# A change to a kernel

A Trainium2 kernel in raw Bass. Each change is traced through the code before it is run; then its result is given, and at the end why.

## The inputs

From the reference program:

~~~python
D_MODEL = 1024
BATCH = 1
SEQ = 1024
DEPTH = 1
HEAD_DIM = 64
N_HEADS_DIL = D_MODEL // (2 * HEAD_DIM)
N_HEADS_NA = D_MODEL // (2 * HEAD_DIM)
WIDTH_DIL = N_HEADS_DIL * HEAD_DIM
WIDTH_NA = N_HEADS_NA * HEAD_DIM
MIX_WIDTH = WIDTH_DIL + WIDTH_NA
DIL_PATTERNS = ((128, 1), (512, 4), (2048, 16))
DIL_BLOCK = 64
GRID_W = 64
NA_WIN_ROWS = 8
NA_WIN_COLS = 16
NA_Q_ROWS = 4
NA_Q_COLS = 16
NA_K_COLS = 32
N_GROUPS = 4
EXPERTS_PER_GROUP = 4
N_EXPERTS = N_GROUPS * EXPERTS_PER_GROUP
TOP_K_EXPERT = 2
D_EXPERT = 256
RMS_EPS = 1e-6
NEG_INF = -1e30
D_MIX = D_MODEL
EPS = 1e-6
GLA_HEADS = 4
GLA_DV_TOTAL = D_MIX // 2
GLA_DK_TOTAL = GLA_DV_TOTAL // 2
GLA_DK = GLA_DK_TOTAL // GLA_HEADS
GLA_DV = GLA_DV_TOTAL // GLA_HEADS
GLA_LOW_RANK = 16
GLA_GATE_NORM = 16.0
GLA_CHUNK = 64
S5_WIDTH = D_MIX // 4
S5_GROUP = 16
S5_GROUPS = S5_WIDTH // S5_GROUP
S5_STATE = 64
S5_DT_MIN = 1e-3
S5_DT_MAX = 1e-1
RG_WIDTH = D_MIX // 4
RG_HEADS = 4
RG_HEAD_DIM = RG_WIDTH // RG_HEADS
def setup_inputs(seed=0):
    out = dict(first_inputs(seed))
    for name, value in second_inputs(seed + 1).items():
        if name != "x":
            out[name + "_2"] = value
    return out
def setup_inputs(seed=0):
    import zlib
    import numpy as np
    out = dict(_drawn_inputs(seed))
    spreads = {}
    factors = {'b_group': 5.342,
     'b_router': 3.451,
     's5_lambda_re_2': 200.0,
     's5_lambda_im_2': 34.92,
     's5_log_dt_2': 30.344,
     's5_c_re_2': 21.416,
     's5_b_re_2': 8.0,
     's5_b_im_2': 8.0,
     's5_c_im_2': 8.0}
    for name, (base, spread) in spreads.items():
        noise = np.random.default_rng([zlib.crc32(name.encode()), seed]).standard_normal(out[name].shape)
        drawn = base * np.exp(spread * noise) if base else spread * noise
        out[name] = __import__('jax').numpy.asarray(drawn.astype(out[name].dtype))
    for name, factor in factors.items():
        out[name] = (out[name] * factor).astype(out[name].dtype)
    return out
~~~

## The kernel

This version passes the check below. Parts that the changes do not touch are left out, as marked.

~~~python
import concourse.bass as bass
from concourse import mybir
from contextlib import ExitStack
import numpy as np
P = 128
S = 1024
D = 1024
NT = D // P
HALF = 512
DH = 64
NH = 16
# ... lines 12 to 18 stand in the diff
F_EXP = 256
NBLK = 2 * S // P + N_EXP - 1
XPG = 6
XBUF = 3
FF = 22
CH = 64
# ... lines 25 to 37 left out
    _at += _n
NCOL = _at
def key_tiles(h, i):
# ... lines 41 to 47 stand in the diff
    y_slots = nc.dram_tensor("y_slots", (NBLK * P, D), f32, kind="Internal").ap()
    ctx = ExitStack()
    with ctx:
        def sb(name, shape, dt=f32):
            return ctx.enter_context(nc.sbuf_tensor(name, shape, dt))
        def sem(name):
# ... lines 54 to 61 stand in the diff
        sp4 = sb("sp4", [P, 2])
        epsc = sb("epsc", [P, 1])
        negm = sb("negm", [P, 4])
# ... lines 65 to 67 left out
        PS = [ctx.enter_context(nc.psum_tensor(f"ps{i}", [P, S], f32)) for i in range(SLOTS)]
        def par(name, c=0, n=1):
            return cst[:, PCOLS[name] + c:PCOLS[name] + c + n]
        def mat(name, c=0, n=P):
            return cst[:, MCOLS[name] + c:MCOLS[name] + c + n]
        ones, ident = mat("ones"), mat("ident")
        mix_ones = ones
        w_loaded = [sem(f"w_loaded{i}") for i in range(RING)]
        mm_done = sem("mm_done")
# ... lines 77 to 80 left out
        s5_loaded = sem("s5_loaded")
# ... lines 82 to 89 left out
        xT_ready, up_ready, hT_ready, y_ready, ysum_ready = (
            sem("xT_ready"), sem("up_ready"), sem("hT_ready"), sem("y_ready"), sem("ysum_ready"))
        ysum_added = sem("ysum_added")
        out_stored = sem("out_stored")
        sq_ready, sq_used, std_ready, normed = sem("sq_ready"), sem("sq_used"), sem("std_ready"), sem("normed")
        eps_set = sem("eps_set")
        qkv_ready = sem("qkv_ready")
        scores_ready, exp_done, probs_ready, pT_ready, heads_done = (
            sem("scores_ready"), sem("exp_done"), sem("probs_ready"), sem("pT_ready"), sem("heads_done"))
        h_ready = sem("h_ready")
        gdiff_ready, gexp_done, tdiff_ready, texp_done = (
# ... lines 101 to 106 stand in the diff
            sem("s5b_ready"), sem("s5bT_ready"), sem("s5x_ready"), sem("s5y_ready"), sem("s5g_ready"), sem("s5s_ready"), sem("s5_ready"))
        s5in_ready, gk_biased, gexps_used, decay_ready, gk_abs, gk_exp, gk_ln, bc_ready, gexps, gprods, klT_ready, state_ready, intra_ready, o_ready, gsilu, gla_ready = (
            sem(n) for n in ("s5in_ready", "gk_biased", "gexps_used", "decay_ready", "gk_abs", "gk_exp", "gk_ln", "bc_ready", "gexps", "gprods", "klT_ready", "state_ready",
                             "intra_ready", "o_ready", "gsilu", "gla_ready"))
        conv0_ready, conv1_ready, gelu_ready, ffact_ready = (
            sem("conv0_ready"), sem("conv1_ready"), sem("gelu_ready"), sem("ffact_ready"))
        dve_link, act_link = sem("dve_link"), sem("act_link")
        final_ready = sem("final_ready")
# ... lines 115 to 117 left out
        U_IN, U_OUT, U_IN2 = 0, 24, 32
# ... lines 119 to 122 left out
        def take(k):
            at[0] += k
            return at[0] - k
        norms = []
        sq_base = [0]
        emptied = {}
        def done(n):
            return n + 1 - sum(c["use"] < n for c in norms)
        def add_norm(src, gain, dst, scratch, tiles, use):
            norms.append(dict(src=src, gain=gain, dst=dst, scratch=scratch, tiles=tiles, use=use, sq0=sq_base[0],
                              index=len(norms)))
            sq_base[0] += tiles
            emptied[use] = (std_ready, len(norms))
# ... lines 136 to 142 stand in the diff
        NU = NH * NT
        use_s, use_t, use_o = {}, {}, {}
        for t in range(NU + LAG_O):
# ... lines 146 to 153 left out
        P_OUT = take(8)
        n_ffn = add_norm(Hp, "norm_ffn", Bp, Wp[10:13], 8, take(1))
# ... lines 156 to 159 left out
        for t in range(NBLK + 2):
            for lag, of in ((0, use_x), (1, use_g), (2, use_y), (1, use_h)):
                if 0 <= t - lag < NBLK:
                    of[t - lag] = take(1)
# ... lines 164 to 175 stand in the diff
        P_KV = take(8)
        P_SC = take(4)
        P_O = []
# ... lines 179 to 191 left out
        emptied[P_ROUTE], emptied[P_RANK] = (gdiff_ready, 1), (rank_read, 1)
# ... lines 193 to 195 left out
        for m in range(8):
            emptied[P_OUT + m] = (h_ready, m + 1)
            emptied[P_XTM + m] = (xtm_ready, m + 1)
            emptied[P_YSUM + m] = (ysum_ready, m + 1)
# ... lines 200 to 228 stand in the diff
              "w2": (368, 8), "t4": (376, 32), "v4b": (408, 32), "c4": (440, 32), "tm": (472, 8), "gs": (480, 8),
              "t5": (488, 32), "nblk": (520, 16), "ends": (536, 16), "start": (552, 16), "fe": (568, NBLK), "fq": (600, NBLK),
# ... lines 231 to 245 left out
        @block.sync
        def _(sp):
# ... lines 248 to 255 stand in the diff
                        sp.wait_ge(blocks_done, sp.value_load(R("ends_i")[0:1, e - XBUF:e - XBUF + 1].bitcast(i32), min_val=1, max_val=NBLK + 1))
                    sp.dma_start(xw[:, (e % XBUF) * XPG * S:(e % XBUF + 1) * XPG * S], w_moe[e]).then_inc(expert_dma[e % XBUF], 16)
                    if e >= 1:
                        sp.wait_ge(expert_dma[(e - 1) % XBUF], 16 * ((e - 1) // XBUF + 1))
                        sp.sem_inc(expert_loaded, 1)
                sp.wait_ge(expert_dma[(N_EXP - 1) % XBUF], 16 * ((N_EXP - 1) // XBUF + 1))
                sp.sem_inc(expert_loaded, 1)
            for i in range(4):
                sp.dma_start(hT[:, 2 * i:2 * i + 2, :], xT[:, 2 * i:2 * i + 2, :]).then_inc(x_loaded[i], 16)
# ... lines 265 to 276 left out
            for t in range(NT):
                sp.wait_ge(final_ready, t + 1)
                sp.dma_start(out[:, t, :], hT[:, t, :]).then_inc(out_stored, 16)
            sp.wait_ge(out_stored, 16 * NT)
        STRIPS = [hT[:, 0:2, :].rearrange("p a b -> p (a b)")[:, 0:STRIP],
                  hT[:, 2:4, :].rearrange("p a b -> p (a b)")[:, 0:STRIP]]
        SB = [hT[:, 4, :], hT[:, 5, :], W[:, 24, :]]
        PT = [hT[:, 6, :], hT[:, 7, :]]
        @block.gpsimd
# ... lines 286 to 292 stand in the diff
                    pool.dma_start(STRIPS[h % 2], dil_strip[h]).then_inc(strip_loaded[h % 2], 16)
                else:
                    pool.dma_start(STRIPS[h % 2][:, 0:NF + NI], na_strip[h - 8]).then_inc(strip_loaded[h % 2], 16)
            pool.wait_ge(heads_done, NU)
            pool.dma_start(hT[:], xT).then_inc(x_again, 16)
# ... lines 298 to 311 left out
            pool.wait_ge(mm_done, done(use_y[NBLK - 1]))
            for tt in range(NT):
                for r, name in enumerate(("p1i", "p2i")):
                    k = (2 * tt + r) % 4
                    if tt >= 2:
# ... lines 317 to 325 stand in the diff
                if n >= SLOTS:
                    pe.wait_ge(*emptied[n - SLOTS])
                return PS[n % SLOTS]
            def unit(u):
                pe.wait_ge(w_loaded[u % RING], 16 * (u // RING + 1))
                return ring[:, u % RING, :]
            def column_tile(u, n, rhs, kt=NT):
                ps, w = slot(n), unit(u)
                for half in range(2):
                    for k in range(kt):
                        mm = pe.matmul(ps[:, half * HALF:(half + 1) * HALF], w[:, k * P:(k + 1) * P],
# ... lines 337 to 354 stand in the diff
                    pe.wait_ge(sq_ready, c["sq0"] + t + 1)
                    for half in range(2):
                        mm = pe.matmul(ps[:, half * HALF:(half + 1) * HALF], ones,
                                       c["scratch"][t % 2][:, half * HALF:(half + 1) * HALF],
                                       start=(t == 0), stop=(t == c["tiles"] - 1))
                    mm.then_inc(sq_used, 1)
            pe.wait_ge(cst_loaded, 16)
            norm(n_mix)
# ... lines 363 to 380 stand in the diff
                pe.wait_ge(probs_ready, u + 1)
                ps = slot(use_t[u])
                for j in range(k1 - k0):
                    mm = pe.transpose(ps[:, j * P:(j + 1) * P], SB[u % 3][:, j * P:(j + 1) * P], ident)
                mm.then_inc(mm_done, 1)
            def mix(u):
                h = u // NT
                k0, k1 = key_tiles(h, u % NT)
# ... lines 389 to 459 left out
            for tt in range(NT):
                pe.wait_ge(ysum_added, tt + 1)
                ps = slot(P_YSUM + tt)
                for k in range(NT):
                    mm = pe.transpose(ps[:, k * P:(k + 1) * P], YG[(2 * tt + 1) % 4][:, k * P:(k + 1) * P], ident)
                mm.then_inc(mm_done, 1)
# ... lines 466 to 521 stand in the diff
                for half in range(2):
                    for k in range(2):
# ... lines 524 to 535 stand in the diff
                ps = slot(P_KLT + m)
                for tt in range(NT):
                    mm = pe.transpose(ps[:, tt * P:(tt + 1) * P], Wp[PG_K + m][:, tt * P:(tt + 1) * P], ident)
                mm.then_inc(mm_done, 1)
            vv = W[:, PG_V:PG_V + 4, :].rearrange("p a (b c) -> p (a b) c", c=HALF)
            for m in range(2):
                pe.wait_ge(klT_ready, m + 1)
                for q4 in range(4):
                    ps = slot(P_KV + 4 * m + q4)
                    for j in range(4):
                        n = 4 * q4 + j
                        r0, tt = (n % 2) * CH, n // 2
# ... lines 548 to 597 left out
        def _(act):
            links = [0]
            def link(ins):
                links[0] += 1
                ins.then_inc(act_link, 1)
                act.wait_ge(act_link, links[0])
            def norm(c, gate=None):
                for t in range(c["tiles"]):
                    if gate is not None:
                        gate(t)
                    if c["sq0"] + t >= 2:
                        act.wait_ge(sq_used, c["sq0"] + t - 1)
                    act.activation(c["scratch"][t % 2], c["src"][t], ACT.Square).then_inc(sq_ready, 1)
                act.wait_ge(sq_used, c["sq0"] + c["tiles"])
                if c["index"]:
                    act.wait_ge(normed, c["index"])
                act.activation(c["scratch"][2], PS[c["use"] % SLOTS][:, :], ACT.Sqrt, bias=epsc[:],
                               scale=1.0 / (P * c["tiles"])).then_inc(std_ready, 1)
# ... lines 616 to 620 left out
            act.wait_ge(normed, 1)
            for m in range(24):
                n = U_QKV + m
                act.wait_ge(mm_done, done(n))
                ps = PS[n % SLOTS]
# ... lines 626 to 634 stand in the diff
                act.wait_ge(scores_ready, u + 1)
                s = SB[u % 3][:, 0:(k1 - k0) * P]
                act.activation(s, s, ACT.Exp, bias=negm[:, u % 4:u % 4 + 1], scale=-1.0,
                               accum_out=den[:, u % 4:u % 4 + 1]).then_inc(exp_done, 1)
            def copy_pT(u):
                k0, k1 = key_tiles(u // NT, u % NT)
                n = use_t[u]
                act.wait_ge(mm_done, done(n))
# ... lines 643 to 684 left out
            def moe_gate(t):
                act.wait_ge(ysum_ready, NT)
            norm(n_fin1, moe_gate)
            def fin1_gate(t):
                act.wait_ge(normed, n_fin1["index"] + 1)
            norm(n_att2, fin1_gate)
# ... lines 691 to 734 stand in the diff
            act.wait_ge(gk_abs, 2)
            link(act.activation(pair(2), pair(2), ACT.Exp, scale=-1.0))
            act.activation(pair(2), pair(2), ACT.Ln, bias=1.0).then_inc(gk_ln, 1)
# ... lines 738 to 777 left out
        def _(dve):
            links = [0]
            def link(ins):
                links[0] += 1
                ins.then_inc(dve_link, 1)
                dve.wait_ge(dve_link, links[0])
            def norm(c, last=None):
                r = c["scratch"][2]
                dve.wait_ge(std_ready, c["index"] + 1)
                link(dve.reciprocal(r, r))
                for t in range(c["tiles"]):
                    g = par(c["gain"], t + (4 if c is n_na else 0))
                    ins = dve.scalar_tensor_tensor(out=c["dst"][t], in0=c["src"][t], scalar=g, in1=r,
                                                   op0=ALU.mult, op1=ALU.mult)
                    if last is not None:
                        ins.then_inc(last, 1)
                if last is None:
                    ins.then_inc(normed, 1)
                    dve.wait_ge(normed, c["index"] + 1)
# ... lines 797 to 1068 left out
            for tt in range(NT):
# ... lines 1070 to 1076 left out
                dve.wait_ge(mm_done, done(P_YSUM + tt))
                cols = hT[:, :, tt * P:(tt + 1) * P]
                dve.tensor_tensor(cols, PS[(P_YSUM + tt) % SLOTS][:, :].rearrange("p (k n) -> p k n", n=P), cols,
# ... lines 1080 to 1088 stand in the diff
                                                   in1=y[:, s_:S], op0=ALU.mult, op1=ALU.add)
                    if s_ < 3:
                        link(ins)
# ... lines 1092 to 1183 stand in the diff
                n = P_GK + m
                dve.wait_ge(mm_done, done(n))
                x = PS[n % SLOTS][:, :]
                dve.tensor_scalar(Wp[m], x, par("gk_bias", m), None, ALU.add).then_inc(gk_biased, 1)
# ... lines 1188 to 1274 left out
    count = ((ad <= 64).astype(int) + ((d % 4 == 0) & (ad <= 256)) + (d % 16 == 0))
# ... lines 1276 to 1289 left out
    return np.ascontiguousarray(np.concatenate([full, inner], axis=2))
# ... lines 1291 to 1293 left out
def pack(i):
# ... lines 1295 to 1299 left out
    def put(name, a, cols=PCOLS):
# ... lines 1301 to 1312 left out
    put("s5_d", tiles(i["s5_d_2"][0]))
# ... lines 1314 to 1317 left out
    put("rg_ba", tiles(i["rg_b_a_2"][0]))
    put("rg_bx", tiles(i["rg_b_x_2"][0]))
    put("rg_lam", tiles(i["rg_lambda_2"][0]))
    put("rg_norm", tiles(i["rg_norm_2"][0]))
# ... lines 1322 to 1333 left out
    rg = np.zeros((P, 4, P), f)
# ... lines 1335 to 1346 left out
    cols = {"dil": [w[:, 512 * n:512 * (n + 1)] for n in range(3)], "na": [w[:, 1536 + 512 * n:1536 + 512 * (n + 1)] for n in range(3)]}
    w_in = column_units(np.concatenate([cols["dil"][0], cols["na"][0], cols["dil"][1], cols["na"][1], cols["dil"][2], cols["na"][2]], 1))
    gate, up = (np.asarray(i[n][0]).reshape(N_EXP, NT, P, F_EXP) for n in ("w_gate", "w_up"))
# ... lines 1350 to 1352 left out
    w_in2 = column_units(np.concatenate([w2[:, 1808:2064], w2[:, 2064:2320], w2[:, 1552:1808], w2[:, 0:512], w2[:, 1024:1536], w2[:, 512:1024]], 1))
    up_u = column_units(i["w_up_2"][0])
# ... lines 1355 to 1373 stand in the diff
    from concourse.bass_utils import run_bass_kernel_spmd
    nc = bacc.Bacc("TRN2", target_bir_lowering=False, num_devices=1)
    arrays = pack({k: np.asarray(v) for k, v in inputs.items()})
    args = [nc.dram_tensor(k, a.shape, mybir.dt.from_np(a.dtype), kind="ExternalInput").ap() for k, a in arrays.items()]
    args.append(nc.dram_tensor("outT", (P, NT, S), mybir.dt.float32, kind="ExternalOutput").ap())
# ... lines 1379 to 1382 left out
~~~

## The check

Each version is built for the chip and then run in the instruction-level simulator with its race detector on. The run must end, and the outputs must be finite and agree with the reference within bounds. A version can fail by a data race, a semaphore race, a deadlock, NaN or inf, wrong values, a read of memory that it has not written, or a refusal by the build. The simulator fills memory that was never written with NaN and refuses most reads of bytes that still belong to an earlier tile.

## Change 1, to the kernel above

~~~diff
--- before.py
+++ after.py
@@ -12,7 +12,7 @@
 NEG = -1e30
 EPS = 1e-6
 SLOTS = 4
-RING = 8
+RING = 4
 STRIP = 1920
 NF, NI = 7 * P, 5 * P
 N_EXP, N_GRP, EPG = 16, 4, 4
@@ -41,7 +41,7 @@
     if h < 8:
         return 0, 8
     return (max(i - 2, 0), min(i + 3, 8)) if 2 <= i <= 5 else ((0, 4) if i < 2 else (4, 8))
-def build(nc, xT, params, w_in, w_out, w_moe, w_in2, w_out2, w_up, w_down, dil_strip, na_strip, s5_mats, out):
+def build(nc, xT, params, w_in, w_out, w_moe, w_in2, w_out2, w_up, w_down, dil_strip, na_strip, s5_b, s5_c, out):
     f32, i32, u32 = mybir.dt.float32, mybir.dt.int32, mybir.dt.uint32
     ALU, ACT, AX = mybir.AluOpType, mybir.ActivationFunctionType, mybir.AxisListType
     x_slots = nc.dram_tensor("x_slots", (NBLK * P, D), f32, kind="Internal").ap()
@@ -54,8 +54,8 @@
             return ctx.enter_context(nc.semaphore(name))
         hT = sb("hT", [P, NT, S])
         ring = sb("ring", [P, RING, NT * P])
-        W = sb("work", [P, 33, S])
-        bT = W[:, 25:33, :]
+        W = sb("work", [P, 37, S])
+        bT = W[:, 29:37, :]
         cst = sb("cst", [P, NCOL])
         small = sb("small", [P, 40, 8])
         s5p = sb("s5p", [P, 26, 8])
@@ -101,6 +101,7 @@
             sem("gdiff_ready"), sem("gexp_done"), sem("tdiff_ready"), sem("texp_done"))
         silu_ready = sem("silu_ready")
         in2_ready = sem("in2_ready")
+        qz_ready, onep_ready, s5v_ready, pool_link, s5c_ready = (sem(n) for n in ("qz_ready", "onep_ready", "s5v_ready", "pool_link", "s5c_ready"))
         conv_ready, gates_ready, tanh_ready, root_ready, ggate_ready, rg_ready = (
             sem("conv_ready"), sem("gates_ready"), sem("tanh_ready"), sem("root_ready"), sem("ggate_ready"), sem("rg_ready"))
         s5b_ready, s5bT_ready, s5x_ready, s5y_ready, s5g_ready, s5s_ready, s5_ready = (
@@ -136,7 +137,7 @@
             return norms[-1]
         Hp = [hT[:, t, :] for t in range(NT)]
         Bp = [bT[:, t, :] for t in range(NT)]
-        Wp = [W[:, t, :] for t in range(25)]
+        Wp = [W[:, t, :] for t in range(29)]
         n_mix = add_norm(Hp, "norm_mix", Bp, Wp[22:25], 8, take(1))
         U_QKV = take(24)
         LAG_T, LAG_O = 2, 3
@@ -164,12 +165,23 @@
         P_YSUM = take(8)
         n_fin1 = add_norm(Hp, "norm_final", Hp, Wp[22:25], 8, take(1))
         n_att2 = add_norm(Hp, "attn_norm", Bp, Wp[22:25], 8, take(1))
-        P_IN2 = take(19)
-        P_RG = take(4)
-        n_rg = add_norm(Wp[2:4], "rg_norm", Bp[6:8], [Wp[4], Wp[5], Wp[19]], 2, take(1))
+        MAIN = [take(1) for _ in range(6)]
         P_S5T = take(2)
-        P_S5 = take(24)
+        P_RG, P_BU, P_CX = [], [], []
+        for c in range(2):
+            P_RG += [take(1), take(1)]
+            MAIN += [take(1)] if c == 0 else [take(1) for _ in range(3)]
+        for j in range(9):
+            if j < 8:
+                P_BU.append(take(2))
+            if j < 4:
+                MAIN.append(take(1))
+            if j >= 1:
+                P_CX.append(take(1))
+        MAIN += [take(1), take(1)]
         P_GLU = take(2)
+        MAIN += [take(1) for _ in range(3)]
+        n_rg = add_norm(Wp[2:4], "rg_norm", Bp[6:8], [Wp[19], Wp[20], Wp[21]], 2, take(1))
         n_s5 = add_norm(Wp[0:2], "s5_norm", Bp[4:6], [Wp[19], Wp[20], Wp[21]], 2, take(1))
         P_GK = take(2)
         P_KLT = take(2)
@@ -200,29 +212,34 @@
             emptied[P_OUT2 + m] = (h_ready, 8 + m + 1)
             emptied[P_DOWN + m] = (h_ready, 16 + m + 1)
             emptied[P_KV + m] = (state_ready, m + 1)
-            emptied[P_S5 + 3 * m] = emptied[P_S5 + 3 * m + 1] = (s5in_ready, m + 1)
-            emptied[P_S5 + 3 * m + 2] = (s5y_ready, m + 1)
+            emptied[P_BU[m]] = emptied[P_BU[m] + 1] = (s5in_ready, m + 1)
+            emptied[P_CX[m]] = (s5y_ready, m + 1)
         for m in range(19):
-            emptied[P_IN2 + m] = (in2_ready, m + 1)
+            emptied[MAIN[m]] = (in2_ready, m + 1)
         for m in range(2):
             emptied[P_S5T + m] = (s5bT_ready, m + 1)
             emptied[P_GLU + m] = (s5s_ready, m + 1)
             emptied[P_GK + m] = (gk_biased, m + 1)
             emptied[P_KLT + m] = (klT_ready, m + 1)
         for m in range(4):
-            emptied[P_RG + m] = (gates_ready, m + 1)
+            emptied[P_RG[m]] = (gates_ready, m + 1)
             emptied[P_SC + m] = (intra_ready, m + 1)
             emptied[P_O[m]] = (o_ready, m + 1)
         for j in range(FF):
             emptied[P_UP + 2 * j] = (conv1_ready, j + 1)
             emptied[P_UP + 2 * j + 1] = (ffact_ready, j + 1)
-        unit_use = [U_QKV + m for m in range(16)] + [U_QKV + 19] * 4 + [U_QKV + 23] * 4 + [P_OUT + m for m in range(8)]
-        unit_use += [P_IN2 + m for m in range(14)] + [P_IN2 + 18] * 4
+        unit_use = [U_QKV + m for m in range(24)] + [P_OUT + m for m in range(8)]
+        unit_use += MAIN[0:18]
         unit_use += [P_OUT2 + m for m in range(8)] + [P_UP + j for j in range(2 * FF)] + [P_DOWN + j // 3 for j in range(24)]
-        Mp = [Wp[0], Wp[1], Wp[18], Wp[22]]
-        PG_U, PG_RX, PG_RG, PG_Q, PG_K, PG_V, PG_G, PG_LOW = 0, 2, 4, 6, 8, 10, 14, 18
+        Mp = Wp[25:29]
+        PG_U, PG_RX, PG_RG, PG_Q, PG_K, PG_V, PG_G = 0, 2, 4, 6, 8, 10, 14
         def pair(p0):
             return W[:, p0:p0 + 2, :]
+        EC, ES, TA, TB = [Wp[19], Wp[21]], [Wp[20], Wp[22]], Wp[23], Wp[24]
+        VR, VI, QA, QB = [Wp[25], Wp[10]], [Wp[26], Wp[11]], Wp[12], Wp[13]
+        BT, YS = [Wp[27], Wp[28]], [Wp[4], Wp[5]]
+        cmat = Wp[18][:, 0:512].rearrange("p (c j n) -> p c j n", c=2, j=8)
+        QZ = [Wp[25], Wp[26]]
         block = ctx.enter_context(nc.Block())
         RV = {"L": (0, 160), "gd": (160, 32), "oh": (192, 32), "gm": (224, 8), "gw": (232, 8), "v4": (240, 32),
               "o1": (272, 32), "o2": (304, 32), "m1": (336, 8), "m2": (344, 8), "d1": (352, 8), "w1": (360, 8),
@@ -248,8 +265,10 @@
             def experts():
                 for e in range(N_EXP):
                     if e == 0:
+                        sp.wait_ge(mm_done, done(use_o[NU - 1]))
+                        sp.wait_ge(heads_done, NU)
+                    if e == 2:
                         sp.wait_ge(mm_done, done(P_RANK - 1))
-                        sp.wait_ge(normed, n_ffn["index"] + 1)
                     if e >= XBUF:
                         if e == XBUF:
                             sp.wait_ge(dispatch_ready, 1)
@@ -286,7 +305,16 @@
         def _(pool):
             pool.memset(epsc[:], EPS).then_inc(eps_set, 1)
             pool.wait_ge(normed, n_mix["index"] + 1)
+            pool.memset(QZ[0][DH:P, :], 0.0)
+            pool.memset(QZ[1][0:DH, :], 0.0)
             for h in range(NH):
+                r = slice((h % 2) * DH, (h % 2 + 1) * DH)
+                if h == 0:
+                    pool.wait_ge(qkv_ready, 8)
+                else:
+                    if h >= 2:
+                        pool.wait_ge(mm_done, done(use_s[NT * (h - 1) - 1]))
+                pool.tensor_copy(QZ[h % 2][r, :], Wp[h // 2][r, :]).then_inc(qz_ready, 1)
                 if h >= 2:
                     pool.wait_ge(scores_ready, NT * (h - 1))
                 if h < 8:
@@ -317,9 +345,25 @@
                         pool.wait_ge(ysum_ready, tt - 1)
                     pool.indirect_dma_start(YG[k], None, y_slots, bass.IndirectOffsetOnAxis(ap=R(name)[:, tt:tt + 1].bitcast(u32), axis=0),
                                             bounds_check=NBLK * P - 1, oob_is_err=True).then_inc(y_gathered[k], 16)
-            pool.wait_ge(rg_ready, 1)
-            pool.wait_ge(normed, n_rg["index"] + 1)
-            pool.dma_start(bT[:, 0:4, :], s5_mats[:, 0:4, :]).then_inc(s5_loaded, 16)
+            pool.wait_ge(ysum_ready, NT)
+            pool.dma_start(W[:, 10:12, :], s5_b).then_inc(s5_loaded, 16)
+            pool.dma_start(Wp[18][:, 0:512], s5_c).then_inc(s5_loaded, 16)
+            links = [0]
+            def link(ins):
+                links[0] += 1
+                ins.then_inc(pool_link, 1)
+                pool.wait_ge(pool_link, links[0])
+            for j in range(8):
+                vr, vi, ec, es = VR[j % 2], VI[j % 2], EC[j % 2], ES[j % 2]
+                pool.wait_ge(s5v_ready, j + 1)
+                if j >= 1:
+                    pool.wait_ge(s5x_ready, j)
+                pool.tensor_tensor(QA, vi, es, ALU.mult)
+                link(pool.tensor_tensor(QB, vr, es, ALU.mult))
+                pool.tensor_tensor(vr, vr, ec, ALU.mult)
+                link(pool.tensor_tensor(vi, vi, ec, ALU.mult))
+                pool.tensor_tensor(vr, vr, QA, ALU.subtract)
+                pool.tensor_tensor(vi, vi, QB, ALU.add).then_inc(s5x_ready, 1)
         @block.tensor
         def _(pe):
             def slot(n):
@@ -337,18 +381,13 @@
                                        rhs[k][:, half * HALF:(half + 1) * HALF], start=(k == 0), stop=(k == kt - 1))
                         if half == 1 and k == kt - 1:
                             mm.then_inc(mm_done, 1)
-            def token_major(u0, n0, lhs):
-                ws = [unit(u0 + j) for j in range(4)]
-                del ws
-                s0 = u0 % RING
+            def token_tile(u, n, lhs):
+                ps, w = slot(n), unit(u)
                 for tt in range(NT):
-                    if tt % 2 == 0:
-                        ps = slot(n0 + tt // 2)
                     for k in range(NT):
-                        mm = pe.matmul(ps[:, (tt % 2) * HALF:(tt % 2 + 1) * HALF], lhs[k][:, tt * P:(tt + 1) * P],
-                                       ring[:, s0:s0 + 4, k * P:(k + 1) * P], start=(k == 0), stop=(k == NT - 1))
-                    if tt % 2 == 1:
-                        mm.then_inc(mm_done, 1)
+                        mm = pe.matmul(ps[:, tt * P:(tt + 1) * P], lhs[k][:, tt * P:(tt + 1) * P],
+                                       w[:, k * P:(k + 1) * P], start=(k == 0), stop=(k == NT - 1))
+                mm.then_inc(mm_done, 1)
             def norm(c):
                 ps = slot(c["use"])
                 for t in range(c["tiles"]):
@@ -363,18 +402,18 @@
             pe.wait_ge(normed, n_mix["index"] + 1)
             for m in range(16):
                 column_tile(U_IN + m, U_QKV + m, Bp)
-            for g in range(2):
-                token_major(U_IN + 16 + 4 * g, U_QKV + 16 + 4 * g, Bp)
+            for m in range(16, 24):
+                token_tile(U_IN + m, U_QKV + m, Bp)
             def scores(u):
                 h, i = u // NT, u % NT
                 k0, k1 = key_tiles(h, i)
-                r0 = (h % 2) * DH
                 ps = slot(use_s[u])
-                q, k = Wp[h // 2], Wp[8 + h // 2]
+                q, k = QZ[h % 2], Wp[8 + h // 2]
+                pe.wait_ge(qz_ready, h + 1)
                 for c0 in range(k0 * P, k1 * P, HALF):
                     c1 = min(c0 + HALF, k1 * P)
-                    mm = pe.matmul(ps[:, c0 - k0 * P:c1 - k0 * P], q[r0:r0 + DH, i * P:(i + 1) * P],
-                                   k[r0:r0 + DH, c0:c1], start=True, stop=True)
+                    mm = pe.matmul(ps[:, c0 - k0 * P:c1 - k0 * P], q[:, i * P:(i + 1) * P],
+                                   k[:, c0:c1], start=True, stop=True)
                 mm.then_inc(mm_done, 1)
             def turn(u):
                 k0, k1 = key_tiles(u // NT, u % NT)
@@ -466,56 +505,62 @@
             norm(n_fin1)
             norm(n_att2)
             pe.wait_ge(normed, n_att2["index"] + 1)
-            for m in range(14):
-                column_tile(U_IN2 + m, P_IN2 + m, Bp)
-            ps = slot(P_IN2 + 14)
-            for half in range(2):
-                for k in range(NT):
-                    mm = pe.matmul(ps[0:16, half * HALF:(half + 1) * HALF], mat("low", k * 16, 16),
-                                   Bp[k][:, half * HALF:(half + 1) * HALF], start=(k == 0), stop=(k == NT - 1))
-            mm.then_inc(mm_done, 1)
-            for j in range(4):
-                unit(U_IN2 + 14 + j)
-            for tt in range(NT):
-                if tt % 2 == 0:
-                    ps = slot(P_IN2 + 15 + tt // 2)
-                for j in range(4):
-                    s0 = (U_IN2 + 14 + j) % RING
-                    c0 = (tt % 2) * HALF + j * P
-                    for k in range(NT):
-                        mm = pe.matmul(ps[:, c0:c0 + P], Bp[k][:, tt * P:(tt + 1) * P], ring[:, s0, k * P:(k + 1) * P],
-                                       start=(k == 0), stop=(k == NT - 1))
-                if tt % 2 == 1:
-                    mm.then_inc(mm_done, 1)
-            pe.wait_ge(conv_ready, 2)
-            for j in range(4):
-                ps = slot(P_RG + j)
-                for half in range(2):
-                    mm = pe.matmul(ps[:, half * HALF:(half + 1) * HALF], mat("rg", j * P),
-                                   Wp[19 + j % 2][:, half * HALF:(half + 1) * HALF], start=True, stop=True)
-                mm.then_inc(mm_done, 1)
-            norm(n_rg)
+            main = [0]
+            def project(count=1):
+                for _ in range(count):
+                    m = main[0]
+                    main[0] += 1
+                    if m < 14:
+                        column_tile(U_IN2 + m, MAIN[m], Bp)
+                    elif m < 18:
+                        token_tile(U_IN2 + m, MAIN[m], Bp)
+                    else:
+                        ps = slot(MAIN[m])
+                        for half in range(2):
+                            for k in range(NT):
+                                mm = pe.matmul(ps[0:16, half * HALF:(half + 1) * HALF], mat("low", k * 16, 16),
+                                               Bp[k][:, half * HALF:(half + 1) * HALF], start=(k == 0), stop=(k == NT - 1))
+                        mm.then_inc(mm_done, 1)
+            project(6)
             pe.wait_ge(s5b_ready, 1)
             for c in range(2):
                 ps = slot(P_S5T + c)
                 for j in range(8):
-                    mm = pe.transpose(ps[:, j * P:(j + 1) * P], Bp[c][:, j * P:(j + 1) * P], ident)
-                mm.then_inc(mm_done, 1)
+                    mm = pe.transpose(ps[:, j * P:(j + 1) * P], Wp[10 + c][:, j * P:(j + 1) * P], ident)
+                mm.then_inc(mm_done, 1)
+            for c in range(2):
+                pe.wait_ge(conv_ready, c + 1)
+                for gate in range(2):
+                    ps = slot(P_RG[2 * c + gate])
+                    for half in range(2):
+                        mm = pe.matmul(ps[:, half * HALF:(half + 1) * HALF], mat("rg", (2 * gate + c) * P),
+                                       Wp[19 + c][:, half * HALF:(half + 1) * HALF], start=True, stop=True)
+                    mm.then_inc(mm_done, 1)
+                project(1 if c == 0 else 3)
             pe.wait_ge(s5bT_ready, 2)
-            for j in range(8):
-                for c in range(2):
-                    ps = slot(P_S5 + 3 * j + c)
+            for j in range(9):
+                if j < 8:
+                    pe.wait_ge(in2_ready, 6)
+                    for c in range(2):
+                        ps = slot(P_BU[j] + c)
+                        for half in range(2):
+                            mm = pe.matmul(ps[:, half * HALF:(half + 1) * HALF], BT[c][:, j * P:(j + 1) * P],
+                                           Wp[PG_U + j // 4][:, half * HALF:(half + 1) * HALF], start=True, stop=True)
+                        mm.then_inc(mm_done, 1)
+                if j < 4:
+                    project()
+                if j >= 1:
+                    i = j - 1
+                    pe.wait_ge(s5x_ready, i + 1)
+                    pe.wait_ge(s5c_ready, 1)
+                    r = 32 * (i % 4)
+                    ps = slot(P_CX[i])
                     for half in range(2):
-                        mm = pe.matmul(ps[:, half * HALF:(half + 1) * HALF], Bp[4 + c][:, j * P:(j + 1) * P],
-                                       Wp[PG_U + j // 4][:, half * HALF:(half + 1) * HALF], start=True, stop=True)
+                        for c, x in enumerate((VR[i % 2], VI[i % 2])):
+                            mm = pe.matmul(ps[r:r + 32, half * HALF:(half + 1) * HALF], cmat[:, c, i, :],
+                                           x[:, half * HALF:(half + 1) * HALF], start=(c == 0), stop=(c == 1))
                     mm.then_inc(mm_done, 1)
-                pe.wait_ge(s5x_ready, j + 1)
-                ps = slot(P_S5 + 3 * j + 2)
-                for half in range(2):
-                    for c in range(2):
-                        mm = pe.matmul(ps[:, half * HALF:(half + 1) * HALF], Bp[2 + c][:, j * P:(j + 1) * P],
-                                       Wp[4 + c][:, half * HALF:(half + 1) * HALF], start=(c == 0), stop=(c == 1))
-                mm.then_inc(mm_done, 1)
+            project(2)
             pe.wait_ge(s5g_ready, 2)
             for m in range(2):
                 ps = slot(P_GLU + m)
@@ -524,12 +569,15 @@
                         mm = pe.matmul(ps[:, half * HALF:(half + 1) * HALF], mat("glu", k * 256 + m * P),
                                        Wp[k][:, half * HALF:(half + 1) * HALF], start=(k == 0), stop=(k == 1))
                 mm.then_inc(mm_done, 1)
+            project(3)
+            norm(n_rg)
             norm(n_s5)
+            pe.wait_ge(in2_ready, 19)
             for m in range(2):
                 ps = slot(P_GK + m)
                 for half in range(2):
                     mm = pe.matmul(ps[:, half * HALF:(half + 1) * HALF], cst[0:16, MCOLS["gkup"] + m * P:MCOLS["gkup"] + (m + 1) * P],
-                                   Wp[PG_LOW][0:16, half * HALF:(half + 1) * HALF], start=True, stop=True)
+                                   Bp[0][0:16, half * HALF:(half + 1) * HALF], start=True, stop=True)
                 mm.then_inc(mm_done, 1)
             pe.wait_ge(gprods, 1)
             for m in range(2):
@@ -626,9 +674,8 @@
                 if m < 16:
                     dst, src = Wp[m], ps[:, :]
                 else:
-                    g, t2 = (m - 16) // 4, (m - 16) % 4
-                    dst = W[:, 16 + 2 * t2:18 + 2 * t2, g * HALF:(g + 1) * HALF]
-                    src = ps[:, :].rearrange("p (a b) -> p a b", a=2)
+                    dst = W[:, 16:24, (m - 16) * P:(m - 15) * P]
+                    src = ps[:, :].rearrange("p (a b) -> p a b", a=NT)
                 act.activation(dst, src, ACT.Copy, scale=DH ** -0.5 if m < 8 else 1.0).then_inc(qkv_ready, 1)
             def expo(u):
                 k0, k1 = key_tiles(u // NT, u % NT)
@@ -691,44 +738,55 @@
             act.wait_ge(normed, n_att2["index"] + 1)
             dsts = [Wp[PG_RX], Wp[PG_RX + 1], Wp[PG_RG], Wp[PG_RG + 1], Wp[PG_U], Wp[PG_U + 1], Wp[PG_Q], Wp[PG_Q + 1],
                     Wp[PG_K], Wp[PG_K + 1]] + [Wp[PG_G + j] for j in range(4)]
-            for m in range(19):
-                n = P_IN2 + m
-                act.wait_ge(mm_done, done(n))
-                ps = PS[n % SLOTS]
-                if m < 14:
-                    dst, src = dsts[m], ps[:, :]
-                elif m == 14:
-                    dst, src = Wp[PG_LOW][0:16, :], ps[0:16, :]
-                else:
-                    dst, src = Wp[PG_V + m - 15], ps[:, :]
-                act.activation(dst, src, ACT.Copy, scale=DH ** -0.5 if m in (6, 7) else 1.0).then_inc(in2_ready, 1)
-            for j in range(4):
-                n = P_RG + j
-                act.wait_ge(mm_done, done(n))
-                act.activation(Wp[21 + j], PS[n % SLOTS][:, :], ACT.Sigmoid,
-                               bias=par("rg_ba" if j < 2 else "rg_bx", j % 2)).then_inc(gates_ready, 1)
-            act.wait_ge(gates_ready, 4)
+            vdst = W[:, PG_V:PG_V + 4, :].rearrange("p a (b c) -> p (a b) c", c=HALF)
+            main = [0]
+            def take_out(count=1):
+                for _ in range(count):
+                    m = main[0]
+                    main[0] += 1
+                    act.wait_ge(mm_done, done(MAIN[m]))
+                    ps = PS[MAIN[m] % SLOTS]
+                    if m < 14:
+                        dst, src = dsts[m], ps[:, :]
+                    elif m < 18:
+                        dst, src = vdst[:, :, (m - 14) * P:(m - 13) * P], ps[:, :].rearrange("p (a b) -> p a b", a=NT)
+                    else:
+                        dst, src = Bp[0][0:16, :], ps[0:16, :]
+                    act.activation(dst, src, ACT.Copy, scale=DH ** -0.5 if m in (6, 7) else 1.0).then_inc(in2_ready, 1)
+            take_out(6)
             for c in range(2):
+                act.wait_ge(mm_done, done(P_S5T + c))
+                act.activation(BT[c], PS[(P_S5T + c) % SLOTS][:, :], ACT.Copy).then_inc(s5bT_ready, 1)
+            for c in range(2):
+                for gate in range(2):
+                    n = P_RG[2 * c + gate]
+                    act.wait_ge(mm_done, done(n))
+                    act.activation(Wp[(23 if gate else 21) + c], PS[n % SLOTS][:, :], ACT.Sigmoid,
+                                   bias=par("rg_bx" if gate else "rg_ba", c)).then_inc(gates_ready, 1)
+                act.wait_ge(gates_ready, 2 * c + 2)
                 act.activation(Wp[21 + c], Wp[21 + c], ACT.Tanh, scale=sp4[:, c:c + 1]).then_inc(tanh_ready, 1)
-            act.wait_ge(tanh_ready, 2)
+                take_out(1 if c == 0 else 3)
             for c in range(2):
-                act.activation(Bp[c], Wp[21 + c], ACT.Sqrt, scale=4.0).then_inc(root_ready, 1)
+                act.wait_ge(in2_ready, 4)
+                act.activation(Wp[PG_RG + c], Wp[PG_RG + c], ACT.Gelu_apprx_tanh).then_inc(ggate_ready, 1)
             for c in range(2):
-                act.activation(Wp[PG_RG + c], Wp[PG_RG + c], ACT.Gelu_apprx_tanh).then_inc(ggate_ready, 1)
-            def rg_gate(t):
-                act.wait_ge(rg_ready, 1)
-            norm(n_rg, rg_gate)
-            for c in range(2):
-                n = P_S5T + c
-                act.wait_ge(mm_done, done(n))
-                act.activation(Bp[4 + c], PS[n % SLOTS][:, :], ACT.Copy).then_inc(s5bT_ready, 1)
+                act.wait_ge(onep_ready, c + 1)
+                act.activation(Wp[21 + c], Wp[21 + c], ACT.Sqrt, scale=4.0).then_inc(root_ready, 1)
+            take_out(4)
             act.wait_ge(s5y_ready, 8)
             for c in range(2):
-                act.activation(Wp[c], Wp[24 - c], ACT.Gelu_apprx_tanh).then_inc(s5g_ready, 1)
+                act.activation(Wp[c], YS[c], ACT.Gelu_apprx_tanh).then_inc(s5g_ready, 1)
+            act.wait_ge(s5x_ready, 8)
+            act.wait_ge(mm_done, done(P_CX[7]))
+            take_out(2)
             for c in range(2):
                 n = P_GLU + c
                 act.wait_ge(mm_done, done(n))
                 act.activation(Wp[22 - c], PS[n % SLOTS][:, :], ACT.Sigmoid, bias=par("b_glu", c)).then_inc(s5s_ready, 1)
+            take_out(3)
+            def rg_gate(t):
+                act.wait_ge(rg_ready, 2)
+            norm(n_rg, rg_gate)
             def s5_gate(t):
                 act.wait_ge(s5_ready, 2)
             norm(n_s5, s5_gate)
@@ -1080,9 +1138,25 @@
                                   ALU.add).then_inc(ysum_ready, 1)
             norm(n_fin1)
             norm(n_att2)
-            dve.wait_ge(in2_ready, 19)
+            dve.wait_ge(s5_loaded, 32)
+            bm, br = [Wp[10], Wp[11]], [Wp[12], Wp[13]]
+            for j in range(8):
+                cols = slice(j * P, (j + 1) * P)
+                dve.tensor_scalar(br[0][:, cols], bm[0][:, cols], s5p[:, 4, j:j + 1], None, ALU.mult)
+                last = dve.tensor_scalar(br[1][:, cols], bm[1][:, cols], s5p[:, 25, j:j + 1], None, ALU.mult)
+            link(last)
+            for j in range(8):
+                cols = slice(j * P, (j + 1) * P)
+                fr = s5p[:, 3, j:j + 1]
+                dve.scalar_tensor_tensor(out=bm[0][:, cols], in0=bm[0][:, cols], scalar=fr, in1=br[1][:, cols],
+                                         op0=ALU.mult, op1=ALU.add)
+                last = dve.scalar_tensor_tensor(out=bm[1][:, cols], in0=bm[1][:, cols], scalar=fr, in1=br[0][:, cols],
+                                                op0=ALU.mult, op1=ALU.add)
+            last.then_inc(s5b_ready, 1)
+            dve.tensor_scalar(Wp[18][:, 256:512], Wp[18][:, 256:512], -1.0, None, ALU.mult).then_inc(s5c_ready, 1)
             for c in range(2):
                 x, y = Wp[PG_RX + c], Wp[19 + c]
+                dve.wait_ge(in2_ready, c + 1)
                 link(dve.tensor_scalar(y, x, par("rg_w", 6 + c), par("rg_cb", c), ALU.mult, ALU.add))
                 for s_ in range(1, 4):
                     ins = dve.scalar_tensor_tensor(out=y[:, s_:S], in0=x[:, 0:S - s_], scalar=par("rg_w", 2 * (3 - s_) + c),
@@ -1092,92 +1166,65 @@
                     else:
                         ins.then_inc(conv_ready, 1)
             dve.wait_ge(conv_ready, 2)
-            dve.wait_ge(tanh_ready, 2)
             for c in range(2):
-                last = dve.tensor_scalar(Bp[2 + c], Wp[21 + c], 1.0, None, ALU.add)
+                xc, th, ix, rc = Wp[19 + c], Wp[21 + c], Wp[23 + c], Wp[25 + c]
+                dve.wait_ge(tanh_ready, c + 1)
+                dve.tensor_scalar(rc, th, 1.0, None, ALU.add).then_inc(onep_ready, 1)
+                dve.wait_ge(onep_ready, c + 1)
+                link(dve.reciprocal(rc, rc))
+                link(dve.tensor_tensor(ix, ix, xc, ALU.mult))
+                link(dve.tensor_scalar(xc, rc, 2.0, -1.0, ALU.mult, ALU.add))
+                dve.wait_ge(root_ready, c + 1)
+                link(dve.tensor_tensor(rc, rc, th, ALU.mult))
+                link(dve.tensor_tensor(ix, ix, rc, ALU.mult))
+                link(dve.tensor_tensor_scan(Wp[PG_RX + c], xc, ix, 0.0, ALU.mult, ALU.add))
+                dve.wait_ge(ggate_ready, c + 1)
+                dve.tensor_tensor(Wp[PG_RX + c], Wp[PG_RX + c], Wp[PG_RG + c], ALU.mult).then_inc(rg_ready, 1)
+            dve.wait_ge(in2_ready, 6)
+            dve.wait_ge(rg_ready, 2)
+            for c in range(2):
+                last = dve.tensor_scalar(YS[c], Wp[PG_U + c], par("s5_d", c), None, ALU.mult)
             link(last)
-            for c in range(2):
-                last = dve.reciprocal(Bp[2 + c], Bp[2 + c])
-            link(last)
-            for c in range(2):
-                dve.tensor_tensor(Wp[23 + c], Wp[23 + c], Wp[19 + c], ALU.mult)
-                last = dve.tensor_scalar(Bp[4 + c], Bp[2 + c], 2.0, -1.0, ALU.mult, ALU.add)
-            link(last)
-            dve.wait_ge(root_ready, 2)
-            for c in range(2):
-                last = dve.tensor_tensor(Bp[2 + c], Bp[2 + c], Bp[c], ALU.mult)
-            link(last)
-            for c in range(2):
-                last = dve.tensor_tensor(Wp[23 + c], Wp[23 + c], Bp[2 + c], ALU.mult)
-            link(last)
-            for c in range(2):
-                last = dve.tensor_tensor_scan(Wp[PG_RX + c], Bp[4 + c], Wp[23 + c], 0.0, ALU.mult, ALU.add)
-            link(last)
-            dve.wait_ge(ggate_ready, 2)
-            for c in range(2):
-                last = dve.tensor_tensor(Wp[PG_RX + c], Wp[PG_RX + c], Wp[PG_RG + c], ALU.mult)
-            last.then_inc(rg_ready, 1)
-            norm(n_rg)
-            dve.wait_ge(s5_loaded, 16)
-            for j in range(8):
-                cols = slice(j * P, (j + 1) * P)
-                fr, fi, nfi = s5p[:, 3, j:j + 1], s5p[:, 4, j:j + 1], s5p[:, 25, j:j + 1]
-                dve.tensor_scalar(Wp[19][:, cols], Bp[0][:, cols], fi, None, ALU.mult)
-                last = dve.tensor_scalar(Wp[20][:, cols], Bp[1][:, cols], nfi, None, ALU.mult)
-            link(last)
-            for j in range(8):
-                cols = slice(j * P, (j + 1) * P)
-                fr = s5p[:, 3, j:j + 1]
-                dve.scalar_tensor_tensor(out=Bp[0][:, cols], in0=Bp[0][:, cols], scalar=fr, in1=Wp[20][:, cols],
-                                         op0=ALU.mult, op1=ALU.add)
-                last = dve.scalar_tensor_tensor(out=Bp[1][:, cols], in0=Bp[1][:, cols], scalar=fr, in1=Wp[19][:, cols],
-                                                op0=ALU.mult, op1=ALU.add)
-            last.then_inc(s5b_ready, 1)
-            ec, es, vr, vi = Wp[2], Wp[3], Wp[19], Wp[20]
-            ta, tb, xr, xi = Wp[21], Wp[22], Wp[4], Wp[5]
-            dve.memset(ec[:, 0:1], 1.0)
-            link(dve.memset(es[:, 0:1], 0.0))
-            for c in range(2):
-                last = dve.tensor_scalar(Wp[24 - c], Wp[PG_U + c], par("s5_d", c), None, ALU.mult)
-            link(last)
+            def s5_out(j):
+                r = slice(32 * (j % 4), 32 * (j % 4) + 32)
+                dve.wait_ge(mm_done, done(P_CX[j]))
+                dve.tensor_tensor(YS[j // 4][r, :], PS[P_CX[j] % SLOTS][r, :], YS[j // 4][r, :], ALU.add).then_inc(s5y_ready, 1)
             for j in range(8):
                 rr = s5p[:, 0, j:j + 1]
+                ec, es, vr, vi = EC[j % 2], ES[j % 2], VR[j % 2], VI[j % 2]
+                if j >= 2:
+                    dve.wait_ge(s5x_ready, j - 1)
+                dve.memset(ec[:, 0:1], 1.0)
+                link(dve.memset(es[:, 0:1], 0.0))
                 for k2 in range(10):
                     n = 1 << k2
                     wc, ws = s5p[:, 5 + 2 * k2, j:j + 1], s5p[:, 6 + 2 * k2, j:j + 1]
-                    dve.tensor_scalar(ta[:, 0:n], es[:, 0:n], ws, None, ALU.mult)
-                    link(dve.tensor_scalar(tb[:, 0:n], ec[:, 0:n], ws, None, ALU.mult))
-                    dve.scalar_tensor_tensor(out=ec[:, n:2 * n], in0=ec[:, 0:n], scalar=wc, in1=ta[:, 0:n],
+                    dve.tensor_scalar(TA[:, 0:n], es[:, 0:n], ws, None, ALU.mult)
+                    link(dve.tensor_scalar(TB[:, 0:n], ec[:, 0:n], ws, None, ALU.mult))
+                    dve.scalar_tensor_tensor(out=ec[:, n:2 * n], in0=ec[:, 0:n], scalar=wc, in1=TA[:, 0:n],
                                              op0=ALU.mult, op1=ALU.subtract)
-                    link(dve.scalar_tensor_tensor(out=es[:, n:2 * n], in0=es[:, 0:n], scalar=wc, in1=tb[:, 0:n],
+                    link(dve.scalar_tensor_tensor(out=es[:, n:2 * n], in0=es[:, 0:n], scalar=wc, in1=TB[:, 0:n],
                                                   op0=ALU.mult, op1=ALU.add))
-                n0 = P_S5 + 3 * j
-                dve.wait_ge(mm_done, done(n0 + 1))
-                bre, bim = PS[n0 % SLOTS][:, :], PS[(n0 + 1) % SLOTS][:, :]
+                dve.wait_ge(mm_done, done(P_BU[j] + 1))
+                if j >= 2:
+                    dve.wait_ge(mm_done, done(P_CX[j - 2]))
+                bre, bim = PS[P_BU[j] % SLOTS][:, :], PS[(P_BU[j] + 1) % SLOTS][:, :]
                 dve.tensor_tensor(vr, bre, ec, ALU.mult)
-                dve.tensor_tensor(ta, bim, es, ALU.mult)
+                dve.tensor_tensor(TA, bim, es, ALU.mult)
                 dve.tensor_tensor(vi, bim, ec, ALU.mult)
-                dve.tensor_tensor(tb, bre, es, ALU.mult).then_inc(s5in_ready, 1)
+                dve.tensor_tensor(TB, bre, es, ALU.mult).then_inc(s5in_ready, 1)
                 dve.wait_ge(s5in_ready, j + 1)
-                dve.tensor_tensor(vr, vr, ta, ALU.add)
-                link(dve.tensor_tensor(vi, vi, tb, ALU.subtract))
+                dve.tensor_tensor(vr, vr, TA, ALU.add)
+                link(dve.tensor_tensor(vi, vi, TB, ALU.subtract))
                 dve.tensor_tensor_scan(vr, rr.to_broadcast([P, S]), vr, 0.0, ALU.mult, ALU.add)
-                link(dve.tensor_tensor_scan(vi, rr.to_broadcast([P, S]), vi, 0.0, ALU.mult, ALU.add))
-                if j:
-                    dve.wait_ge(mm_done, done(n0 - 1))
-                dve.tensor_tensor(xr, vr, ec, ALU.mult)
-                dve.tensor_tensor(ta, vi, es, ALU.mult)
-                dve.tensor_tensor(xi, vi, ec, ALU.mult)
-                link(dve.tensor_tensor(tb, vr, es, ALU.mult))
-                dve.tensor_tensor(xr, xr, ta, ALU.subtract)
-                dve.scalar_tensor_tensor(out=xi, in0=xi, scalar=-1.0, in1=tb, op0=ALU.mult,
-                                         op1=ALU.subtract).then_inc(s5x_ready, 1)
-                dve.wait_ge(mm_done, done(n0 + 2))
-                acc = Wp[24 - j // 4]
-                dve.tensor_tensor(acc, PS[(n0 + 2) % SLOTS][:, :], acc, ALU.add).then_inc(s5y_ready, 1)
+                dve.tensor_tensor_scan(vi, rr.to_broadcast([P, S]), vi, 0.0, ALU.mult, ALU.add).then_inc(s5v_ready, 1)
+                if j >= 1:
+                    s5_out(j - 1)
+            s5_out(7)
             dve.wait_ge(s5s_ready, 2)
             for c in range(2):
                 dve.tensor_tensor(Wp[c], Wp[c], Wp[22 - c], ALU.mult).then_inc(s5_ready, 1)
+            norm(n_rg)
             norm(n_s5)
             bcp, ex = pair(0), pair(2)
             for m in range(2):
@@ -1355,19 +1402,18 @@
     w_up = np.stack([up_u[j // 2 + (j % 2) * FF] for j in range(2 * FF)])
     down = column_units(np.concatenate([i["w_down_2"][0], np.zeros((2 * P, D), f)], 0))
     w_down = np.ascontiguousarray(down.reshape(8, P, 3, NT * P).transpose(0, 2, 1, 3).reshape(24, P, NT * P))
-    mats = np.zeros((P, 4, 8, P), f)
+    bm, cm = np.zeros((P, 2, 8, P), f), np.zeros((P, 2, 8, 32), f)
     for g in range(16):
         r, j, c0 = (g % 2) * 64, g // 2, (g % 8) * 16
-        mats[r:r + 64, 0, j, c0:c0 + 16] = i["s5_b_re_2"][0][g]
-        mats[r:r + 64, 1, j, c0:c0 + 16] = i["s5_b_im_2"][0][g]
-        mats[r:r + 64, 2, j, c0:c0 + 16] = i["s5_c_re_2"][0][g].T
-        mats[r:r + 64, 3, j, c0:c0 + 16] = i["s5_c_im_2"][0][g].T
+        for n, part in enumerate(("re", "im")):
+            bm[r:r + 64, n, j, c0:c0 + 16] = i[f"s5_b_{part}_2"][0][g]
+            cm[r:r + 64, n, j, (g % 2) * 16:(g % 2) * 16 + 16] = i[f"s5_c_{part}_2"][0][g].T
     return {
         "xT": np.ascontiguousarray(x.T.reshape(NT, P, S).transpose(1, 0, 2)),
         "params": cst, "w_in_units": w_in, "w_out_units": column_units(i["w_out"][0]), "w_moe": moe,
         "w_in2_units": w_in2, "w_out2_units": column_units(i["w_out_2"][0]), "w_up_units": w_up, "w_down_units": w_down,
         "dil_strip": dilated_strips(), "na_strip": neighbourhood_strips(np.asarray(i["rpb"][0])),
-        "s5_mats": mats.reshape(P, 4, 8 * P),
+        "s5_b": bm.reshape(P, 2, 8 * P), "s5_c": cm.reshape(P, 512),
     }
 def kernel(**inputs):
     import concourse.bacc as bacc
~~~

### Trace

1. Hunks in order.
- `RING` 8→4 and `W` 33→37 tiles; `bT` becomes W[29:37]; `Wp` has 29 tiles.
- `s5_mats` splits into `s5_b`, `s5_c`; five semaphores are added.
- PSUM uses after `n_att2` are renumbered: `MAIN`, `P_S5T`, `P_RG`, `P_BU`, `P_CX`, `P_GLU`, `n_rg`, `n_s5`. `n_rg` scratch becomes Wp[19], Wp[20], Wp[21].
- `emptied` and `unit_use` follow; `Mp` moves to Wp[25:29]; aliases EC, ES, VR, VI, QA, QB, BT, YS, cmat, QZ appear.
- sp: experts 0 and 1 load earlier. pool: zero-padded queries, S5 loads, a rotation per j.
- PE: `token_tile`, full-height scores, interleaved projections. ACT: `take_out`, reordered S5 and recurrence work. DVE: the S5 matrices come first, then conv, recurrence, scan and norms. pack: new layouts.

2. Space. The ring loses 4 tiles of 4096 bytes and `W` gains 4, so the two cancel. The small semaphores do not enter SBUF.

3. Ring. `column_tile` and `token_tile` each hold one unit and a `P_DOWN` tile holds three, so four slots suffice. `unit_use` has 24 + 8 entries before `MAIN[0:18]`, matching `U_IN2 = 32`. The low projection is MAIN[18] and takes no unit.

4. Zero-padded queries. For h=0, pool waits `qkv_ready` 8, so all eight query tiles are written; QZ[0] rows 64–127 and QZ[1] rows 0–63 were zeroed. For h=2 it waits `done(use_s[7])`, the last score of head 0; for h=15, `done(use_s[111])`, head 13. PE waits `qz_ready` h+1. The memset has no increment of its own, but the Trainium skill's GPSIMD page says an instruction completes only when all eight cores report, and each core takes its instructions one after another. The later copy's increment therefore covers the memset.

5. Expert loads. e=0 waits for the last mix matmul and `heads_done`; e=2 waits `done(P_RANK - 1)`. `n_ffn` uses Wp[10:13]. Does expert 0 or 1 land on it? The definition of `xw` is left out, so no fault is claimed here.

6. PSUM order, numbered from MAIN[0]=0: MAIN 0–5; S5T 6,7; RG 8,9; MAIN6 10; RG 11,12; MAIN7–9 13–15; BU0 16,17; MAIN10 18; BU1 19,20; MAIN11 21; CX0 22; BU2 23,24; and at the end CX7 43; MAIN14,15 44,45; GLU 46,47; MAIN16–18 48–50; `n_rg` 51; `n_s5` 52. PE issues in exactly this order.

7. Can these slots deadlock? BU1's second tile (20) needs `s5in_ready` 1. DVE reaches it after the recurrence, which needs gates, tanh, gelu and root; ACT does all of them before `take_out(4)`. CX0 (22) needs MAIN10 emptied, which is that `take_out(4)`. CX1 (26) needs `s5y_ready` 1, given by `s5_out(0)` at the end of DVE's j=1. BU5 (34) needs CX2 emptied, done at the end of j=3. CX7 (43) needs CX5 emptied (`s5y_ready` 6), done in j=6. GLU (46) needs `s5g_ready` 2, after `s5_out(7)`. MAIN16 (48) needs `in2_ready` 15, from `take_out(2)`, which stands before the sigmoids. No cycle appears.

8. S5 buffers. BT is written by ACT and covered by `s5bT_ready` 2. VR[1], VI[1] are Wp[10], Wp[11], the old B matrices; DVE writes them at j=1 after BU1 completed, and PE issued that after `s5bT_ready`, thus after the transposes. At j=2 DVE waits `s5x_ready` 1 before rewriting EC[0] and `done(P_CX[0])` before VR[0]. Pool waits `s5x_ready` j before reusing QA, QB. V goes to Wp[10:14] only after ACT waits `s5x_ready` 8 and `done(P_CX[7])`. These are ordered.

9. CX output occupies 32 partitions at r = 0, 32, 64 or 96, and the stationary operand has 32 columns. `s5_out` reads the same quadrant of PSUM and of YS. The operands are legal, and pack puts the two groups of j in columns 0–15 and 16–31, matching the 32j row order of the channels.

10. Recurrence. The root is written over Wp[21+c] only after `onep_ready` c+1, by which time DVE has read the tanh once; DVE reads the root after `root_ready`. `xc` is overwritten after `tanh_ready`, which follows both gate matmuls for that c. YS overwrites Wp[4], Wp[5] after `rg_ready` 2. All closed.

11. Now the tail, with moved norm scratch. ACT writes `Wp[22 - c]` by the sigmoid: c=0 gives Wp[22], c=1 gives Wp[21]. DVE waits `s5s_ready` 2, then reads them in `dve.tensor_tensor(Wp[c], Wp[c], Wp[22 - c], ALU.mult).then_inc(s5_ready, 1)`. ACT goes on to `take_out(3)` and `norm(n_rg, rg_gate)`, whose last instruction writes `c["scratch"][2]`, now Wp[21]. Does anything make that Sqrt wait for DVE's read of Wp[21]?

12. ACT's waits after the sigmoid: mm_done for MAIN16–18; `rg_ready` 2, raised long before; `sq_used`; `normed` at `n_rg`'s index, met by `n_att2`. PE's waits on the path: `in2_ready` 15 and 16, `s5s_ready` 1 and 2 (both raised by ACT), the ring loads, and `sq_ready`. The ring loads wait on earlier matmuls. None needs `s5_ready`. Only `s5_gate` waits `s5_ready` 2, and `norm(n_s5, s5_gate)` comes after this norm.

13. Earlier, `n_rg` used Wp[4], Wp[5], Wp[19] and ran before the S5 work; only `n_s5` used Wp[21], behind `s5_gate`. The move keeps that gate on the second norm while the first now overwrites Wp[21]. DVE may still be reading Wp[21] for c=1 when ACT writes the standard deviation there. The three projections in between make the overlap unlikely in time, but time is not an order.

14. The squares in Wp[19], Wp[20] are safe: their last users are the pool rotations under `s5x_ready` 8. The low projection in Bp[0][0:16] follows the last matmul that reads Bp.

15. Weighing: the slot order and the new S5 exchange hold. What remains is the unordered pair on Wp[21], DVE's gating multiply for c=1 against ACT's Sqrt in `norm(n_rg)`. A race detector that follows semaphores should report it as a data race. Values would probably come out right, so the detector is what decides; the unseen `xw` placement is a second, unproved risk of the same kind.

Verdict before the run: it fails with a data race (chance of passing: 14 in 100).

### Result

The version failed with a data race.

~~~text
RaceCondition: Single-core race (core 0)
WRITE(work) without proper synchronization with prior op READ(work) which is DVE instruction #1551, but this WRITE is only synchronized with DVE instructions through #1549.
Prior Instruction I-15079 : DVE TensorTensor out=[dt.float32@work_set+1024:[[37888, 128], [1, 1024]]] in=[dt.float32@work_set+1024:[[37888, 128], [1, 1024]], dt.float32@work_set+21504:[[37888, 128], [1, 1024]]] op=AluOpType.mult  update:S[s5_ready]++1
Current Instruction I-11993 : ACT Activation wait:S[normed]>=6 out=[dt.float32@work_set+21504:[[37888, 128], [1, 1024]]] in=[dt.float32@ps3_set:[[1024, 128], [1, 1024]], dt.float32@epsc_set:[[1, 128], [1, 1]], 0.00390625, 0] func=ActivationFunctionType.Sqrt  update:S[std_ready]++1
~~~

## Trying a fix

Steps 11 to 13 found this fault. Offset 21504 is 21 × 1024, hence Wp[21]: DVE #1551 is the c=1 multiply, while the ACT Sqrt (scale 1/256) covers DVE only through #1549. `rg_gate` must also wait for both `s5_ready` increments.

~~~diff
--- before.py
+++ after.py
@@ -787,4 +787,5 @@
             def rg_gate(t):
                 act.wait_ge(rg_ready, 2)
+                act.wait_ge(s5_ready, 2)
             norm(n_rg, rg_gate)
             def s5_gate(t):
~~~

The second `s5_ready` increment sits on the multiply that reads Wp[21], so the Sqrt now follows it. No cycle arises: DVE reaches both multiplies after `s5s_ready` 2, which ACT raises earlier, and DVE enters `norm(n_rg)` only afterwards. Two increments meet a wait for two, and no space changes. The remaining risk is a hidden fault in the GLA tail, with its moved `Mp` tiles and low projection in Bp[0], partly unprinted. Chance of passing: 86 in 100.

The patched version passed the check.

The run confirms that ordering the Sqrt after both multiplies clears the reported race and that no later fault follows in the simulator; the patched version was not run on a chip. The patch cures the fault. It gives up an overlap: the gate also holds both Squares, though they write Wp[19] and Wp[20]. "`rg_gate` must also wait" is too strong: a wait directly before the Sqrt would do.

## Why change 1 failed

The rule is the check's, and the Trainium skill's overview says the same: engines run independently unless a semaphore orders them. Before the change, ACT issued this norm ahead of the S5 work, so its last scratch write preceded the sigmoids and the gating multiplies, and only the later norm needed `s5_gate`. The chip has the same unprotected pair; whether the two overlap there is not run.

The trace in hindsight. The verdict before the run was right. Steps 11 and 12 decided it, and both hold: they found the pair and showed that no wait on the path comes from `s5_ready`. In step 12, "The ring loads wait on earlier matmuls" rests on left-out lines; so does the open `xw` question in step 5. The patched version keeps those lines and adds only one wait, so its pass in the simulator covers them too.

To carry over. When a block of work is moved past another or given new scratch tiles, check each tile, the last one written included, against its earlier readers and writers on other engines, and name the semaphore order that reaches this write and not only a later one.
